# A change to a kernel

A Trainium2 kernel in Tile for eight cores. Each change is traced through the code before it is run; then its result is given, and at the end why.

## The reference

~~~python
import math
import jax, jax.numpy as jnp
from jax import lax
import numpy as np
D_MODEL = 1024
BATCH = 1
SEQ = 1024
DEPTH = 1
CHUNK = 64
N_META = 16
N_SB_HEADS = 8
SB_HEAD_DIM = 64
SB_WIDTH = N_SB_HEADS * SB_HEAD_DIM
CONV_CHANNELS = 512
CONV_KERNEL = 31
MIX_WIDTH = SB_WIDTH + CONV_CHANNELS
IN_COLS = 3 * SB_WIDTH + 2 * CONV_CHANNELS
D_FF = ((8 * D_MODEL // 3 + 255) // 256) * 256
QUERY_BLOCK = 128
EPS = 1e-6
kernel_name = "hybrid_stickbreak_conformer_conv_block"
def _rmsnorm(x, g):
    xf = x.astype(jnp.float32)
    y = xf * lax.rsqrt(jnp.mean(xf * xf, axis=-1, keepdims=True) + EPS)
    return (y * g.astype(jnp.float32)).astype(x.dtype)
def _layernorm(x, g, b):
    xf = x.astype(jnp.float32)
    mu = jnp.mean(xf, axis=-1, keepdims=True)
    var = jnp.mean(jnp.square(xf - mu), axis=-1, keepdims=True)
    y = (xf - mu) * lax.rsqrt(var + EPS)
    return (y * g.astype(jnp.float32) + b.astype(jnp.float32)).astype(x.dtype)
def _stick_breaking_attention(q, k, v):
    b, l, h, dh = q.shape
    n_blocks = -(-l // QUERY_BLOCK)
    lp = n_blocks * QUERY_BLOCK
    pad = [(0, 0), (0, lp - l), (0, 0), (0, 0)]
    q = jnp.pad(q, pad)
    k = jnp.pad(k, pad)
    v = jnp.pad(v, pad)
    scale = 1.0 / math.sqrt(dh)
    q_blocks = q.reshape(b, n_blocks, QUERY_BLOCK, h, dh).transpose(1, 0, 2, 3, 4)
    starts = jnp.arange(n_blocks, dtype=jnp.int32) * QUERY_BLOCK
    key_pos = jnp.arange(lp, dtype=jnp.int32)
    def one_block(args):
        qi, start = args
        z = jnp.einsum('bqhd,bkhd->bhqk', qi, k).astype(jnp.float32) * scale
        t = start + jnp.arange(QUERY_BLOCK, dtype=jnp.int32)
        mask = key_pos[None, :] < t[:, None]
        log_beta = jax.nn.log_sigmoid(z)
        log_1m_beta = jnp.where(mask, jax.nn.log_sigmoid(-z), 0.0)
        rev = lax.cumsum(log_1m_beta, axis=3, reverse=True)
        excl = jnp.concatenate([rev[..., 1:], jnp.zeros_like(rev[..., :1])], axis=-1)
        w = jnp.where(mask, jnp.exp(log_beta + excl), 0.0)
        return jnp.einsum('bhqk,bkhd->bqhd', w.astype(v.dtype), v)
    out = lax.map(one_block, (q_blocks, starts))
    out = out.transpose(1, 0, 2, 3, 4).reshape(b, lp, h, dh)
    return out[:, :l]
def _conformer_conv(a, gate, dw_w, dw_b, ln_g, ln_b):
    u = a * jax.nn.sigmoid(gate)
    c = u.shape[-1]
    u = lax.conv_general_dilated(
        u, dw_w.astype(u.dtype)[:, None, :], window_strides=(1,),
        padding=[(CONV_KERNEL - 1, 0)],
        dimension_numbers=('NWC', 'WIO', 'NWC'), feature_group_count=c)
    u = u + dw_b.astype(u.dtype)
    u = _layernorm(u, ln_g, ln_b)
    return jax.nn.silu(u)
def setup_float32(seed: int = 0) -> dict:
    key = jax.random.key(0)
    ks = jax.random.split(key, 16)
    f32 = jnp.float32
    nrm = lambda k, shape, s: jax.random.normal(k, shape, f32) * s
    return {
        "x": jax.random.normal(ks[0], (BATCH, SEQ, D_MODEL), f32),
        "meta_tokens": nrm(ks[1], (N_META, D_MODEL), 1.0),
        "mix_norm_g": 1.0 + nrm(ks[2], (DEPTH, D_MODEL), 0.02),
        "w_in": nrm(ks[3], (DEPTH, D_MODEL, IN_COLS), D_MODEL ** -0.5),
        "conv_dw_w": nrm(ks[4], (DEPTH, CONV_KERNEL, CONV_CHANNELS), CONV_KERNEL ** -0.5),
        "conv_dw_b": nrm(ks[5], (DEPTH, CONV_CHANNELS), 0.02),
        "conv_ln_g": 1.0 + nrm(ks[6], (DEPTH, CONV_CHANNELS), 0.02),
        "conv_ln_b": nrm(ks[7], (DEPTH, CONV_CHANNELS), 0.02),
        "w_out": nrm(ks[8], (DEPTH, MIX_WIDTH, D_MODEL), MIX_WIDTH ** -0.5),
        "ffn_norm_g": 1.0 + nrm(ks[9], (DEPTH, D_MODEL), 0.02),
        "w_gate": nrm(ks[10], (DEPTH, D_MODEL, D_FF), D_MODEL ** -0.5),
        "w_up": nrm(ks[11], (DEPTH, D_MODEL, D_FF), D_MODEL ** -0.5),
        "w_down": nrm(ks[12], (DEPTH, D_FF, D_MODEL), D_FF ** -0.5),
        "final_norm_g": 1.0 + nrm(ks[13], (D_MODEL,), 0.02),
    }
def reference_float32(x, meta_tokens, mix_norm_g, w_in, conv_dw_w, conv_dw_b, conv_ln_g, conv_ln_b,
              w_out, ffn_norm_g, w_gate, w_up, w_down, final_norm_g):
    b = x.shape[0]
    meta = jnp.broadcast_to(meta_tokens.astype(x.dtype)[None], (b, N_META, D_MODEL))
    h = jnp.concatenate([meta, x], axis=1)
    l = h.shape[1]
    for i in range(DEPTH):
        hn = _rmsnorm(h, mix_norm_g[i])
        proj = jnp.einsum('bld,dc->blc', hn, w_in[i])
        q, k, v, ca, cg = jnp.split(
            proj, [SB_WIDTH, 2 * SB_WIDTH, 3 * SB_WIDTH, 3 * SB_WIDTH + CONV_CHANNELS], axis=-1)
        heads = lambda t: t.reshape(b, l, N_SB_HEADS, SB_HEAD_DIM)
        attn = _stick_breaking_attention(heads(q), heads(k), heads(v)).reshape(b, l, SB_WIDTH)
        conv = _conformer_conv(ca, cg, conv_dw_w[i], conv_dw_b[i], conv_ln_g[i], conv_ln_b[i])
        mixed = jnp.concatenate([attn, conv], axis=-1)
        h = h + jnp.einsum('blc,cd->bld', mixed, w_out[i])
        hn = _rmsnorm(h, ffn_norm_g[i])
        g = jnp.einsum('bld,df->blf', hn, w_gate[i])
        u = jnp.einsum('bld,df->blf', hn, w_up[i])
        h = h + jnp.einsum('blf,fd->bld', jax.nn.silu(g) * u, w_down[i])
    h = _rmsnorm(h, final_norm_g)
    return h[:, N_META:]
_drawn_inputs = setup_float32
def setup_float32(seed=0):
    import zlib
    import numpy as np
    out = dict(_drawn_inputs(seed))
    spreads = {}
    factors = {'mix_norm_g': 4.137,
     'conv_dw_b': 3.813,
     'conv_ln_g': 15.863,
     'conv_ln_b': 36.056,
     'ffn_norm_g': 4.37,
     'final_norm_g': 20.543}
    for name, (base, spread) in spreads.items():
        noise = np.random.default_rng([zlib.crc32(name.encode()), seed]).standard_normal(out[name].shape)
        drawn = base * np.exp(spread * noise) if base else spread * noise
        out[name] = __import__('jax').numpy.asarray(drawn.astype(out[name].dtype))
    for name, factor in factors.items():
        out[name] = (out[name] * factor).astype(out[name].dtype)
    return out
def setup_inputs():
    return {k: jnp.asarray(v).astype(jnp.bfloat16) for k, v in setup_float32(0).items()}
def reference(**inputs):
    out = reference_float32(**{k: v.astype(jnp.float32) for k, v in inputs.items()})
    return jax.tree.map(lambda v: v.astype(jnp.bfloat16), out)
~~~

## The kernel

This version passes the check below.

~~~python
import concourse.bass as bass
import concourse.tile as tile
from concourse import mybir
from concourse.kernels.custom_comms.mesh import tile_mesh_alltoall_device
from concourse.libnrt import PhysicalAddress, get_dma_mask_from_physical
from concourse.replica_groups import logical_to_physical_core_id
BF = mybir.dt.bfloat16
F32 = mybir.dt.float32
AF = mybir.ActivationFunctionType
OP = mybir.AluOpType
GROUPS = [list(range(8))]
EPS = 1e-6
D = 1024
KT = 8
NT = 1040
FF = 2816
NEG = -1.0e30
def input_shard_spec():
    ax = ("core_a", "core_b", "hbm")
    return {
        "x": (None, ax, None),
        "conv_dw_w": (None, None, ax),
        "conv_dw_b": (None, ax),
    }
def kernel(tc, ins, outs):
    nc = tc.nc
    out = outs[0]
    x = ins["x"][0]
    meta = ins["meta_tokens"]
    SZ = 190 * 1024
    with tc.sbuf_pool(name="s", bufs=1) as sp, tc.psum_pool(name="ps", bufs=1) as psum:
        WG, WU, WD, WO = 0, 45056, 90112, 135168
        R2 = WO + 16384
        class Region:
            def __init__(self, base, end):
                self.at, self.end = base, end
            def size(self, shape, dt):
                n = 1
                for k in shape[1:]:
                    n *= k
                n *= 4 if dt == F32 else 2
                return -(-n // 32) * 32
            def tile(self, shape, dt, name):
                n = self.size(shape, dt)
                t = sp.tile(shape, dt, name=name, offset=self.at, bufs=1)
                self.at += n
                assert self.at <= self.end, (name, self.at)
                return t
            def later(self, shape, dt, name):
                at = self.at
                self.at += self.size(shape, dt)
                assert self.at <= self.end, (name, self.at)
                return lambda: sp.tile(shape, dt, name=name, offset=at, bufs=1)
            def ring(self, shape, dt, name, bufs):
                n = self.size(shape, dt)
                base = self.at
                self.at += n * bufs
                assert self.at <= self.end, (name, self.at)
                cnt = [0]
                def get():
                    i = cnt[0]
                    cnt[0] += 1
                    return sp.tile(shape, dt, name=f"{name}_{i}", offset=base + (i % bufs) * n)
                return get
        C = Region(R2, SZ)
        xown = C.tile([128, D], BF, "xown")
        ident = C.tile([128, 128], BF, "ident")
        ones = C.tile([128, 128], BF, "ones")
        mhalf = C.tile([128, 1], F32, "mhalf")
        scr = C.tile([128, 2], F32, "scr")
        gfb = C.tile([128, 8], BF, "gfb")
        gf = C.tile([128, 8], F32, "gf")
        lng = C.tile([128, 4], BF, "lng")
        lnb = C.tile([128, 4], BF, "lnb")
        lngf = C.tile([128, 4], F32, "lngf")
        lnbf = C.tile([128, 4], F32, "lnbf")
        gm = C.tile([128, KT], BF, "gm")
        glb = C.tile([128, D], BF, "glb")
        apk = C.tile([128, 4, 128], BF, "apk")
        cmx = C.tile([128, 4, 128], BF, "cmx")
        R3 = C.at
        B = Region(R3, SZ)
        A = Region(WD, WD + 45056)
        hm = [B.tile([128, 2, 128], BF, f"hm{i}") for i in range(4)]
        hall = [B.tile([128, 8, 2, 128], BF, f"hall{i}") for i in range(4)]
        win = B.tile([128, KT, 5, 64], BF, "win")
        MT = B.at
        mt = B.tile([16, D], BF, "mt")
        mxs = B.tile([16, D], BF, "mxs")
        f32ring = B.ring([128, 512], F32, "f32", 4)
        print("proj end", B.at, SZ, flush=True)
        junk = sp.tile([128, D], BF, name="junk", offset=WD + 36000)
        xs = sp.tile([128, D], BF, name="xs", offset=WD + 38048)
        qT = A.tile([128, D], BF, "qT")
        kT = A.tile([128, D], BF, "kT")
        kmt = A.tile([128, 240], BF, "kmt")
        onesp = A.tile([128, 240], BF, "onesp")
        identp = A.tile([128, 240], BF, "identp")
        tri = A.tile([128, 128], BF, "tri")
        tri16 = A.tile([128, 128], BF, "tri16")
        hmeta = A.tile([128, KT, 16], BF, "hmeta")
        nones = A.tile([128, 128], BF, "nones")
        mask = A.tile([128, 128], BF, "mask")
        vsb = A.tile([128, 8, 64], BF, "vsb")
        vm = A.tile([128, 8, 64], BF, "vm")
        vmeta = A.tile([128, 64], BF, "vmeta")
        mgs = A.tile([128, 16], F32, "mgs")
        mtg = A.tile([64, 16], F32, "mtg")
        U = A.tile([128, 15 + NT // 2], BF, "U")
        sw = A.tile([128, 16, 2, 64], BF, "sw")
        i2 = A.tile([128, 64], BF, "i2")
        dw = A.tile([31, 2, 64], BF, "dw")
        w2 = A.tile([128, 32], BF, "w2")
        dwb = A.tile([128, 1], BF, "dwb")
        dwbf = A.tile([128, 1], F32, "dwbf")
        sm = A.tile([128, 8], F32, "sm")
        sm2 = A.tile([128, 8], F32, "sm2")
        st6 = A.tile([128, 6], F32, "st6")
        mv = A.tile([128, 4], F32, "mv")
        apay = A.tile([128, 8, 64], BF, "apay")
        arecv = A.tile([128, 8, 64], BF, "arecv")
        cn = A.tile([128, 512], BF, "cn")
        make_SP = A.later([128, 4736], BF, "SP")
        make_LB = A.later([128, 4736], BF, "LB")
        make_C = A.later([128, 3840], BF, "C")
        print("att end", A.at, WD + 45056, flush=True)
        wo = sp.tile([128, KT, D], BF, name="wo", offset=WO)
        wg = sp.tile([128, KT, FF], BF, name="wg", offset=WG)
        wu = sp.tile([128, KT, FF], BF, name="wu", offset=WU)
        chunks = [(i * 512, min(512, FF - i * 512)) for i in range(6)]
        ET = mybir.EngineType
        region = tc.manual_schedule()
        region.__enter__()
        if True:
            uses = {}
            def bank(name, shape, dt, *banks):
                k = uses.get(banks, 0)
                uses[banks] = k + 1
                return psum.tile(shape, dt, name=f"{name}_{banks[0]}_{k}", offset=2048 * banks[k % len(banks)])
            qk = [bank("qk", [128, 512], F32, g) for g in range(2)]
            ccp = [bank("cc", [128, 512], F32, 2 + g) for g in range(2)]
            def rstd(dst, tmp, src, n):
                nc.gpsimd.tensor_scalar(tmp, src, EPS, None, op0=OP.add)
                nc.gpsimd.tensor_tensor(out=dst, in0=tmp, in1=mhalf[:n], op=OP.pow)
            wos = ins["w_out"][0].rearrange("(kt p) n -> p kt n", p=128)
            wgs = ins["w_gate"][0].rearrange("(kt p) n -> p kt n", p=128)
            wus = ins["w_up"][0].rearrange("(kt p) n -> p kt n", p=128)
            wlist = []
            for kt in (4, 5, 6, 7, 0, 1, 2, 3):
                wlist.append((wo[:, kt], wos[:, kt], wo[:, kt, 0:1]))
            for (o, n) in chunks:
                for dst, src in ((wg, wgs), (wu, wus)):
                    step = 4 if n < 512 else 1 if o < 1536 else 2
                    for k in range(0, KT, step):
                        wlist.append((dst[:, k : k + step, o : o + n], src[:, k : k + step, o : o + n], dst[:, k, o : o + 1]))
            wpos = [0]
            def weights(upto):
                for d, s, _ in wlist[wpos[0] : upto]:
                    nc.sync.dma_start(out=d, in_=s)
                wpos[0] = max(wpos[0], upto)
            def hold(src, copy):
                g = wlist[wpos[0]][2]
                copy(g[0 : src.shape[0]], src)
            with tc.collective(replica_groups=GROUPS, shared_outs=[h[:] for h in hall], sems=4) as cc:
                nc.sync.dma_start(out=xown[:], in_=x[:, :])
                nc.scalar.dma_start(out=mt[:], in_=meta[:, :])
                nc.scalar.dma_start(out=gm[:], in_=ins["mix_norm_g"][0].rearrange("(kt p) -> p kt", p=128), allow_slow_non_contiguous=True)
                pid = nc.sync.partition_id()
                win_src = ins["w_in"][0].rearrange("(kt p) (f e) -> p kt f e", p=128, f=5)
                def load_win(f):
                    nc.sync.dma_start(out=win[:, :, f], in_=win_src[:, :, f, bass.ds(pid * 64, 64)])
                for f in (0, 1, 3, 4):
                    load_win(f)
                nc.vector.memset(apay[:], 0.0)
                nc.vector.memset(scr[:], 0.0)
                nc.vector.memset(mhalf[:], -0.5)
                nc.vector.memset(ones[:], 1.0)
                nc.vector.memset(nones[:], -1.0)
                nc.vector.memset(mask[:], 0.0)
                nc.vector.memset(w2[:], 0.0)
                nc.vector.memset(U[:, 0:15], 0.0)
                nc.vector.memset(qT[64:128], 0.0)
                nc.vector.memset(kT[64:128], 0.0)
                nc.vector.memset(vmeta[:], 0.0)
                nc.vector.memset(kmt[:], 0.0)
                nc.vector.memset(identp[:], 0.0)
                nc.vector.memset(onesp[:], 0.0)
                nc.vector.memset(onesp[:, 112:128], -1.0)
                nc.scalar.activation(scr[:, 1:2], scr[:, 0:1], AF.Softplus)
                nc.gpsimd.memset(ident[:], 1.0)
                nc.gpsimd.affine_select(ident[:], ident[:], pattern=[[1, 128]], compare_op=OP.is_equal, fill=0.0, base=0, channel_multiplier=-1)
                for k in range(2):
                    nc.gpsimd.dma_start(out=dw[:, k], in_=ins["conv_dw_w"][0])
                dwb_src = ins["conv_dw_b"][0].rearrange("(c o) -> c o", o=1)
                nc.gpsimd.dma_start(out=dwb[0:64], in_=dwb_src, allow_slow_non_contiguous=True)
                nc.scalar.activation(junk[:, 0:576], xown[:, 0:576], AF.Square, scale=1.0 / 32.0, accum_out=sm[:, 0:1])
                nc.vector.scalar_tensor_tensor(junk[:, 576:1024], in0=xown[:, 576:1024], scalar=1.0 / 1024.0, in1=xown[:, 576:1024], op0=OP.mult, op1=OP.mult, accum_out=sm[:, 3:4])
                nc.vector.scalar_tensor_tensor(sm[:, 1:2], in0=sm[:, 0:1], scalar=EPS, in1=sm[:, 3:4], op0=OP.add, op1=OP.add)
                nc.gpsimd.tensor_tensor(out=sm[:, 2:3], in0=sm[:, 1:2], in1=mhalf[:], op=OP.pow)
                nc.scalar.activation(mxs[:], mt[:], AF.Square, scale=1.0 / 32.0, accum_out=sm2[:16, 0:1])
                warm = bank("warm", [128, 512], F32, 4)
                def warmup(n):
                    for _ in range(n):
                        nc.tensor.matmul(warm[:], lhsT=apay[:, 0:2].rearrange("p a b -> p (a b)"), rhs=apay[:].rearrange("p a b -> p (a b)"), start=True, stop=True)
                warmup(9)
                for q in range(4):
                    s = slice(q * 256, q * 256 + 256)
                    nc.vector.tensor_scalar(xs[:, s], xown[:, s], sm[:, 2:3], None, op0=OP.mult)
                for q in range(4):
                    hp = bank("hp", [128, 2, 128], BF, 6, 7)
                    for k in range(2):
                        kt = q * 2 + k
                        nc.tensor.transpose(hp[:, k], xs[:, kt * 128 : (kt + 1) * 128], ident[:])
                    (nc.vector.tensor_copy if q % 2 == 0 else nc.scalar.copy)(hm[q][:], hp[:])
                if True:
                    for q in range(4):
                        cc.remote_dma_broadcast_einops(hall[q][:].rearrange("p r k t -> p r (k t)"), hm[q][:].rearrange("p k t -> p (k t)"), remote_sem=cc.sems[q], repeat="R p f -> S p R f")
                    nc.vector.tensor_copy(win[:, 0, 2, 0:1], hm[3][:, 0, 0:1])
                    load_win(2)
                    nc.sync.dma_start(out=dwb[64:128], in_=dwb_src, allow_slow_non_contiguous=True)
                    nc.sync.dma_start(out=lng[:], in_=ins["conv_ln_g"][0].rearrange("(j p) -> p j", p=128), allow_slow_non_contiguous=True)
                    nc.sync.dma_start(out=lnb[:], in_=ins["conv_ln_b"][0].rearrange("(j p) -> p j", p=128), allow_slow_non_contiguous=True)
                    nc.sync.dma_start(out=gfb[:], in_=ins["ffn_norm_g"][0].rearrange("(kt p) -> p kt", p=128), allow_slow_non_contiguous=True)
                    weights(32)
                    warmup(8)
                    rstd(sm2[:16, 2:3], sm2[:16, 1:2], sm2[:16, 0:1], 16)
                    for f in (0, 1):
                        nc.vector.tensor_tensor(out=win[:, :, f], in0=win[:, :, f], in1=gm[:].unsqueeze(2).broadcast_to([128, KT, 64]), op=OP.mult)
                    nc.vector.tensor_scalar(mxs[:], mt[:], sm2[:16, 2:3], None, op0=OP.mult)
                    mp = bank("mp", [128, KT, 16], BF, 5)
                    for kt in range(KT):
                        nc.tensor.transpose(mp[:, kt], mxs[:, kt * 128 : (kt + 1) * 128], ident[:16, :16])
                    wt = bank("wt", [128, 32], BF, 4)
                    nc.tensor.transpose(wt[:, 0:31], dw[:].rearrange("j a c -> j (a c)"), ident[0:31, 0:31])
                    warm = bank("warm", [128, 512], F32, 7)
                    warmup(5)
                    nc.vector.tensor_copy(hmeta[:], mp[:])
                    nc.vector.tensor_copy(i2[0:64], ident[0:64, 0:64])
                    nc.vector.tensor_copy(i2[64:128], ident[64:128, 64:128])
                    nc.vector.tensor_copy(identp[:, 112:128], ident[:, 0:16])
                    nc.vector.tensor_scalar(w2[0:64, 1:32], wt[0:64, 0:31], 0.5, None, op0=OP.mult)
                    nc.vector.tensor_scalar(w2[64:128, 0:31], wt[64:128, 0:31], 0.5, None, op0=OP.mult)
                    for f in (3, 4, 2):
                        nc.vector.tensor_tensor(out=win[:, :, f], in0=win[:, :, f], in1=gm[:].unsqueeze(2).broadcast_to([128, KT, 64]), op=OP.mult)
                    nc.gpsimd.affine_select(mask[:], mask[:], pattern=[[1, 128]], compare_op=OP.is_gt, fill=NEG, base=0, channel_multiplier=-1)
                    nc.gpsimd.memset(tri[:], -1.0)
                    nc.gpsimd.affine_select(tri[:], tri[:], pattern=[[-1, 128]], compare_op=OP.is_gt, fill=0.0, base=0, channel_multiplier=1)
                    t16 = tri16[:].rearrange("p (b k) -> p b k", k=16)
                    nc.gpsimd.affine_select(t16, tri[:].rearrange("p (b k) -> p b k", k=16), pattern=[[16, 8], [0, 16]], compare_op=OP.is_ge, fill=0.0, base=15, channel_multiplier=-1)
                    for p2 in range(2):
                        st = 1 - p2
                        w2v = w2[:].rearrange("p (d two) -> p d two", two=2)[:, :, st : st + 1]
                        nc.gpsimd.tensor_tensor(
                            out=sw[:, :, p2, :],
                            in0=i2[:].unsqueeze(1).broadcast_to([128, 16, 64]),
                            in1=w2v.broadcast_to([128, 16, 64]),
                            op=OP.mult,
                        )
                    for q in range(4):
                        cc.wait_inc(cc.sems[q], 16, acquire=[hall[q][:]])
            def hseg(kt, g):
                return hall[kt // 2][:, 4 * g : 4 * g + 4, kt % 2, :]
            def htile(kt, r):
                return hall[kt // 2][:, r, kt % 2, :]
            def wcol(kt, f):
                return win[:, kt, f : f + 2].rearrange("p a b -> p (a b)")
            def mm(out_, kt, f, rhs):
                nc.tensor.matmul(out_, lhsT=wcol(kt, f), rhs=rhs, start=kt == 0, stop=kt == KT - 1)
            def gate(g, a, t, n, s0):
                nc.scalar.activation(t, g, AF.Tanh, scale=0.5)
                def mul():
                    for p in range(2):
                        nc.vector.scalar_tensor_tensor(
                            U[p * 64 : (p + 1) * 64, 15 + s0 : 15 + s0 + n // 2],
                            in0=t.rearrange("c (s two) -> c s two", two=2)[:, :, p],
                            scalar=1.0,
                            in1=a.rearrange("c (s two) -> c s two", two=2)[:, :, p],
                            op0=OP.add,
                            op1=OP.mult,
                        )
                return mul
            mq = bank("mq", [128, 3, 64], F32, 5)
            for kt in range(KT):
                mm(mq[:, 0, 0:16], kt, 0, hmeta[:, kt])
            for kt in range(KT):
                nc.tensor.matmul(mq[:16, 1, :], lhsT=hmeta[:, kt], rhs=win[:, kt, 2], start=kt == 0, stop=kt == KT - 1)
            for kt in range(KT):
                mm(mq[:, 2, 0:16], kt, 3, hmeta[:, kt])
            nc.vector.tensor_copy(kmt[0:64, 112:128], mq[64:128, 0, 0:16])
            nc.vector.tensor_copy(vmeta[:16], mq[:16, 1, :])
            nc.vector.tensor_copy(mgs[:], mq[:, 2, 0:16])
            def project_conv(g, lo, hi):
                for kt in range(lo, hi):
                    mm(ccp[g][:], kt, 3, hseg(kt, g))
            def project_qk(lo, hi):
                for g in (1, 0):
                    for kt in range(lo, hi):
                        mm(qk[g][:], kt, 0, hseg(kt, g))
            for q in range(4):
                project_qk(2 * q, 2 * q + 2)
                if q < 2:
                    for g in range(2):
                        project_conv(g, 2 * q, 2 * q + 2)
            vp = bank("vp", [128, 8, 64], F32, 7)
            def project_v(r):
                for kt in range(KT):
                    nc.tensor.matmul(vp[:, r], lhsT=htile(kt, r), rhs=win[:, kt, 2], start=kt == 0, stop=kt == KT - 1)
            vmp = bank("vmp", [128, 8, 64], F32, 6)
            for i in range(8):
                nc.tensor.matmul(vmp[:, i], lhsT=identp[:, 112 - 16 * i : 240 - 16 * i], rhs=vmeta[:], start=True, stop=True)
            for g in (1, 0):
                nc.vector.tensor_copy(kT[0:64, g * 512 : g * 512 + 512], qk[g][64:128])
                nc.scalar.copy(qT[0:64, g * 512 : g * 512 + 512], qk[g][0:64])
            nc.vector.tensor_copy(vm[:], vmp[:])
            cpay = sp.tile([64, 8, 128], BF, name="cpay", offset=MT)
            crecv = sp.tile([64, 8, 128], BF, name="crecv", offset=MT + 2048)
            SP, LB, CC = make_SP(), make_LB(), make_C()
            groups = [[(1, 7), (1, 5)], [(1, 6), (0, 2)], [(1, 4)], [(1, 3)], [(1, 2)], [(1, 1)], [(1, 0)], [(0, 3), (0, 1)], [(0, 0)], ["meta"]]
            where = {}
            for b, members in enumerate(groups):
                o = 0
                for m in members:
                    if m == "meta":
                        n = 128
                    else:
                        h, j = m
                        n = 128 * (4 * h + 4 - max(j, 4 * h))
                    where[m] = (b, o, n)
                    o += n
            def piece(t, m):
                b, o, n = where[m]
                return t[:, b * 512 + o : b * 512 + o + n]
            def width(b):
                return sum(where[m][2] for m in groups[b])
            later = {}
            at = 0
            for h in (1, 0):
                top = 4 * h + 3
                later[h, top] = piece(SP, (h, top))
                for j in reversed(range(top)):
                    n = where[h, j][2]
                    later[h, j] = CC[:, at : at + n] if (h, j) != (0, 0) else cn[:]
                    at += n
            def scores(b):
                z = bank("z", [128, 512], F32, 4, 5, 6)
                ops = []
                for m in groups[b]:
                    _, o, n = where[m]
                    if m == "meta":
                        for i in range(8):
                            ops.append((z[:, 0:128], kmt[:, 112 - 16 * i : 240 - 16 * i], qT[:, 128 * i : 128 * i + 128]))
                    else:
                        h, j = m
                        q0 = 128 * max(j, 4 * h)
                        ops.append((z[:, o : o + n], kT[:, 128 * j : 128 * j + 128], qT[:, q0 : q0 + n]))
                        if j >= 4 * h:
                            ops.append((z[:, o : o + 128], ident[:], mask[:]))
                for k, (d, l, r) in enumerate(ops):
                    nc.tensor.matmul(d, lhsT=l, rhs=r, start=k == 0, stop=k == len(ops) - 1)
                w = width(b)
                s32 = f32ring()
                nc.scalar.activation(s32[:, :w], z[:, :w], AF.Softplus, scale=0.125)
                nc.gpsimd.tensor_copy(SP[:, 512 * b : 512 * b + w], s32[:, :w])
                nc.vector.scalar_tensor_tensor(LB[:, 512 * b : 512 * b + w], in0=z[:, :w], scalar=0.125, in1=s32[:, :w], op0=OP.mult, op1=OP.subtract)
            def add_later(h, j):
                n, n1 = where[h, j][2], where[h, j + 1][2]
                s = piece(SP, (h, j))
                d = later[h, j]
                if n > n1:
                    nc.vector.tensor_copy(d[:, 0 : n - n1], s[:, 0 : n - n1])
                nc.vector.tensor_tensor(out=d[:, n - n1 : n], in0=s[:, n - n1 : n], in1=later[h, j + 1], op=OP.add)
            def weigh(b):
                p = bank("p", [128, 512], F32, 0, 1, 5, 6, 4)
                ops = []
                for m in groups[b]:
                    _, o, n = where[m]
                    d = p[:, o : o + n]
                    ops.append((d, tri16[:] if m == "meta" else tri[:], piece(SP, m)))
                    ops.append((d, ident[:], piece(LB, m)))
                    if m == "meta":
                        for i in range(8):
                            ops.append((d, onesp[:, 112 - 16 * i : 240 - 16 * i], later[i // 4, 0][:, 128 * (i % 4) : 128 * (i % 4) + 128]))
                    elif (m[0], m[1] + 1) in later:
                        s = later[m[0], m[1] + 1]
                        n1 = where[m[0], m[1] + 1][2]
                        ops.append((p[:, o + n - n1 : o + n], nones[:], s))
                for k, (d, l, r) in enumerate(ops):
                    nc.tensor.matmul(d, lhsT=l, rhs=r, start=k == 0, stop=k == len(ops) - 1)
                w = width(b)
                nc.scalar.activation(LB[:, 512 * b : 512 * b + w], p[:, :w], AF.Exp)
            def values(av, i):
                h = i // 4
                for j in range(i + 1):
                    c = 128 * (i - max(j, 4 * h))
                    nc.tensor.matmul(av[:, i], lhsT=piece(LB, (h, j))[:, c : c + 128], rhs=vsb[:, j], start=j == 0, stop=False)
                nc.tensor.matmul(av[:, i], lhsT=piece(LB, "meta"), rhs=vm[:, i], start=False, stop=True)
            def conv(cv, lo, hi):
                for d in range(lo, hi):
                    nc.tensor.matmul(cv[:], lhsT=sw[:, d].rearrange("p a b -> p (a b)"), rhs=U[:, d + 8 : d + 8 + 512], start=d == 0, stop=d == 15)
            def conv_send(cv):
                for p in range(2):
                    nc.scalar.activation(
                        cpay[:].rearrange("c r (s two) -> c (r s) two", two=2)[:, :, p],
                        cv[p * 64 : (p + 1) * 64],
                        AF.Identity,
                        bias=dwbf[p * 64 : (p + 1) * 64],
                    )
                hold(cpay[:, 0, 1:2], nc.scalar.copy)
                weights(46)
                tile_mesh_alltoall_device(tc, crecv[:], cpay[:], replica_groups=GROUPS)
            def conv_norm():
                ct = bank("ct", [128, 512], BF, 3)
                for c in range(8):
                    nc.tensor.transpose(ct[:, c * 64 : (c + 1) * 64], crecv[:, c], ident[0:64, 0:64])
                nc.vector.bn_stats(st6[:], ct[:])
                nc.vector.bn_aggr(mv[:, 0:2], st6[:])
                rstd(mv[:, 3:4], mv[:, 2:3], mv[:, 1:2], 128)
                return ct
            def conv_affine(ct):
                nc.vector.scalar_tensor_tensor(mv[:, 2:3], in0=mv[:, 0:1], scalar=-1.0, in1=mv[:, 3:4], op0=OP.mult, op1=OP.mult)
                nc.scalar.activation(cn[:], ct[:], AF.Identity, scale=mv[:, 3:4], bias=mv[:, 2:3])
            def conv_silu():
                ctb = bank("ctb", [128, 4, 128], BF, 2)
                for j in range(4):
                    nc.tensor.transpose(ctb[:, j], cn[:, j * 128 : (j + 1) * 128], ident[:])
                for j in range(4):
                    nc.scalar.activation(cmx[:, j], ctb[:, j], AF.Silu, scale=lngf[:, j : j + 1], bias=lnbf[:, j : j + 1])
            def out_residual(m):
                nc.tensor.matmul(ho[m // 4][:, m % 4], lhsT=xown[:, m * 128 : (m + 1) * 128], rhs=ident[:], start=m % 4 == 0, stop=False)
            def out_conv(m):
                hm = ho[m // 4][:, m % 4]
                cs = slice(m * 128, (m + 1) * 128)
                for j in range(4):
                    nc.tensor.matmul(hm, lhsT=wo[:, 4 + j, cs], rhs=cmx[:, j], start=False, stop=False)
            fills = [lambda kt=kt: project_conv(0, kt, kt + 1) for kt in range(4, 8)]
            fills += [lambda kt=kt: project_conv(1, kt, kt + 1) for kt in range(4, 8)]
            fills += [lambda r=r: project_v(r) for r in range(8)]
            def fill(n):
                for _ in range(n):
                    if fills:
                        fills.pop(0)()
            adds = {1: [(1, 6)], 2: [(1, 5)], 3: [(1, 4)], 4: [(1, 3)], 5: [(1, 2)], 6: [(1, 1)], 7: [(1, 0), (0, 2)], 8: [(0, 1)], 9: [(0, 0)]}
            for b in range(10):
                scores(b)
                if b:
                    for h, j in adds.get(b - 1, ()):
                        add_later(h, j)
                fill(2)
            add_later(0, 1)
            add_later(0, 0)
            fill(20)
            nc.gpsimd.tensor_copy(dwbf[:], dwb[:])
            nc.gpsimd.tensor_copy(lngf[:], lng[:])
            nc.gpsimd.tensor_copy(lnbf[:], lnb[:])
            nc.gpsimd.tensor_copy(gf[:], gfb[:])
            gate(mgs[64:128], mgs[0:64], mtg[:], 16, 0)()
            t0_, t1_ = f32ring(), f32ring()
            gate(ccp[0][64:128], ccp[0][0:64], t0_[0:64], 512, 8)()
            gate(ccp[1][64:128], ccp[1][0:64], t1_[0:64], 512, 264)()
            nc.scalar.copy(vsb[:], vp[:])
            cv = bank("cv", [128, 512], F32, 2)
            for b in range(4):
                weigh(b)
            conv(cv, 0, 16)
            conv_send(cv)
            for b in (4, 5, 6, 9, 7, 8):
                weigh(b)
            nc.scalar.activation(scr[:, 1:2], scr[:, 0:1], AF.Silu)
            av = bank("av", [128, 8, 64], F32, 7)
            for i in (7, 6, 5, 4, 3, 2, 1, 0):
                values(av, i)
            nc.vector.tensor_copy(apay[:], av[:])
            hold(apay[:, 0, 0:1], nc.vector.tensor_copy)
            tile_mesh_alltoall_device(tc, arecv[:], apay[:], replica_groups=GROUPS)
            ho = [bank("ho", [128, 4, 128], F32, 5 + i) for i in range(2)]
            for m in range(8):
                out_residual(m)
            ct = conv_norm()
            conv_affine(ct)
            conv_silu()
            for m in range(8):
                out_conv(m)
            ap = bank("ap", [128, 4, 128], BF, 0)
            for j in range(4):
                nc.tensor.transpose(ap[:, j], arecv[:, 2 * j : 2 * j + 2].rearrange("p a b -> p (a b)"), ident[:])
            nc.vector.tensor_copy(apk[:], ap[:])
            weights(len(wlist))
            F = Region(R3, SZ)
            hT = F.tile([128, 8, 128], BF, "hT")
            hTr = F.tile([128, 8, 128], BF, "hTr")
            sq = F.tile([128, 8, 128], BF, "sq")
            aT = F.tile([128, 22, 128], BF, "aT")
            oL = F.tile([128, 512], BF, "oL")
            oR = F.tile([128, 512], BF, "oR")
            t0 = F.tile([128, 512], F32, "t0")
            junk2 = F.tile([128, 512], BF, "junk2")
            ms = F.tile([128, 4], F32, "ms")
            ms3 = F.tile([128, 6], F32, "ms3")
            rs = F.tile([128, 128], F32, "rs")
            re = F.tile([128, 128], F32, "re")
            idf = F.tile([128, 128], F32, "idf")
            gr = F.ring([128, 4, 128], F32, "gs", 2)
            slr = F.ring([128, 4, 128], F32, "sl", 2)
            ur = F.ring([128, 4, 128], F32, "us", 2)
            for m in range(8):
                hm = ho[m // 4][:, m % 4]
                for j in range(4):
                    nc.tensor.matmul(hm, lhsT=wo[:, j, m * 128 : (m + 1) * 128], rhs=apk[:, j], start=False, stop=j == 3 and m % 4 == 3)
                if m % 4 == 3:
                    nc.vector.tensor_tensor(out=hT[:, m - 3 : m + 1], in0=ho[m // 4][:], in1=gf[:, m - 3 : m + 1].unsqueeze(2).broadcast_to([128, 4, 128]), op=OP.mult)
                    nc.scalar.activation(sq[:, m - 3 : m + 1], ho[m // 4][:], AF.Square, scale=1.0 / 32.0)
                    nc.scalar.copy(hTr[:, m - 3 : m + 1], ho[m // 4][:])
        if True:
            wd = sp.tile([128, 22, D], BF, name="wd", offset=WD)
            wds = ins["w_down"][0].rearrange("(f p) n -> p f n", p=128)
            nc.sync.dma_start(out=glb[:], in_=ins["final_norm_g"].rearrange("(o n) -> o n", o=1).broadcast_to([128, D]))
            for i in range(2):
                s = slice(i * 512, (i + 1) * 512)
                for f in range(0, 22, 2):
                    nc.sync.dma_start(out=wd[:, f : f + 2, s], in_=wds[:, f : f + 2, s])
            def up(ci):
                o, n = chunks[ci]
                nf = n // 128
                g = bank("g", [128, 4, 128], F32, 2, 3)
                u = bank("u", [128, 4, 128], F32, 0, 1)
                for kt in range(KT):
                    for f in range(nf):
                        nc.tensor.matmul(g[:, f], lhsT=wg[:, kt, o + f * 128 : o + f * 128 + 128], rhs=hT[:, kt], start=kt == 0 and f == 0, stop=kt == KT - 1 and f == nf - 1)
                if ci == 0:
                    ss = bank("ss", [128, 2, 128], F32, 4)
                    for m in range(8):
                        nc.tensor.matmul(ss[:, 0, 0:1], lhsT=sq[:, m], rhs=ones[:, 0:1], start=m == 0, stop=m == 7)
                    nc.vector.tensor_scalar(ms[:, 2:3], ss[:, 0, 0:1], EPS, None, op0=OP.add)
                    nc.gpsimd.tensor_tensor(out=ms[:, 3:4], in0=ms[:, 2:3], in1=mhalf[:], op=OP.pow)
                    nc.vector.tensor_copy(re[:], ms[:, 3:4].broadcast_to([128, 128]))
                    nc.vector.tensor_copy(idf[:], ident[:])
                for kt in range(KT):
                    for f in range(nf):
                        nc.tensor.matmul(u[:, f], lhsT=wu[:, kt, o + f * 128 : o + f * 128 + 128], rhs=hT[:, kt], start=kt == 0 and f == 0, stop=kt == KT - 1 and f == nf - 1)
                if ci == 0:
                    nc.tensor.matmul(ss[:, 1], lhsT=re[:], rhs=idf[:], start=True, stop=True)
                    nc.vector.tensor_copy(rs[:], ss[:, 1])
                gs, sl, us = gr(), slr(), ur()
                rb = rs[:].unsqueeze(1).broadcast_to([128, nf, 128])
                nc.vector.tensor_tensor(out=gs[:, :nf], in0=g[:, :nf], in1=rb, op=OP.mult)
                nc.scalar.activation(sl[:, :nf], gs[:, :nf], AF.Silu)
                nc.vector.tensor_tensor(out=us[:, :nf], in0=u[:, :nf], in1=rb, op=OP.mult)
                nc.vector.tensor_tensor(out=aT[:, ci * 4 : ci * 4 + nf], in0=us[:, :nf], in1=sl[:, :nf], op=OP.mult)
            for ci in range(6):
                up(ci)
            root = nc.partition_id(engines=[ET.SP, ET.Activation])
            dn = [bank("dn", [128, 512], F32, 5 + i) for i in range(2)]
            for i in range(2):
                for m in range(4):
                    nc.tensor.matmul(dn[i][:, m * 128 : (m + 1) * 128], lhsT=hTr[:, i * 4 + m], rhs=ident[:], start=m == 0, stop=False)
                for f in range(22):
                    nc.tensor.matmul(dn[i][:], lhsT=aT[:, f], rhs=wd[:, f, i * 512 : (i + 1) * 512], start=False, stop=f == 21)
                nc.scalar.activation(junk2[:], dn[i][:], AF.Square, scale=1.0 / 32.0, accum_out=ms3[:, i : i + 1])
                if i == 0:
                    nc.vector.tensor_tensor(out=t0[:], in0=dn[0][:], in1=glb[:, 0:512], op=OP.mult)
            nc.vector.scalar_tensor_tensor(ms3[:, 2:3], in0=ms3[:, 0:1], scalar=EPS, in1=ms3[:, 1:2], op0=OP.add, op1=OP.add)
            nc.gpsimd.tensor_tensor(out=ms3[:, 3:4], in0=ms3[:, 2:3], in1=mhalf[:], op=OP.pow)
            nc.vector.tensor_scalar(oL[:], t0[:], ms3[:, 3:4], None, op0=OP.mult)
            nc.vector.scalar_tensor_tensor(oR[:], in0=dn[1][:], scalar=ms3[:, 3:4], in1=glb[:, 512:1024], op0=OP.mult, op1=OP.mult)
            nc.sync.dma_start(out=out[0, 0:128, 0:512], in_=oL[:])
            nc.scalar.dma_start(out=out[0, 0:128, 512:1024], in_=oR[:])
            parts = [oL, oR]
            every = [sp.tile([128, 7, 512], BF, name=f"every{i}", offset=WO + 7168 * i) for i in range(2)]
            with tc.collective(replica_groups=GROUPS, shared_outs=[e[:] for e in every], sems=14) as cc:
                for arm in tc.SwitchCoreId([mybir.EngineType.Pool], n=128):
                    rank = arm.logical % 8
                    first = arm.logical - rank
                    to = logical_to_physical_core_id(first, arm.node_id_4)
                    if rank:
                        pa = PhysicalAddress.from_phys(to, node_id=arm.node_id_4)
                        for i in range(2):
                            cc.remote_dma(
                                every[i][:, rank - 1],
                                parts[i][:],
                                remote_sem=cc.sems[i * 7 + rank - 1],
                                pid=pa.pnc,
                                routing_id=pa.rid,
                                dma_engine_mask=get_dma_mask_from_physical(int(arm) % 128, to),
                            )
                    else:
                        cc.wait_entry_barrier(synchronizes=[e[:] for e in every])
                        for i in range(2):
                            for r in range(1, 8):
                                src = logical_to_physical_core_id(first + r, arm.node_id_4)
                                n = bin(get_dma_mask_from_physical(src, to)).count("1")
                                cc.wait_inc(cc.sems[i * 7 + r - 1], n, acquire=[every[i][:, r - 1]])
            with tc.If(root == 0):
                for i in range(2):
                    for r in range(1, 8):
                        eng = nc.sync if r % 2 else nc.scalar
                        eng.dma_start(out=out[0, r * 128 : (r + 1) * 128, i * 512 : (i + 1) * 512], in_=every[i][:, r - 1])
            region.__exit__(None, None, None)
~~~

## The check

Each version is built for the chip and then run in the instruction-level simulator with its race detector on. The run must end, and the outputs must be finite and agree with the reference within bounds. A version can fail by a data race, a semaphore race, a deadlock, NaN or inf, wrong values, a read of memory that it has not written, or a refusal by the build. The simulator fills memory that was never written with NaN and refuses most reads of bytes that still belong to an earlier tile. Tile gives a tile its slot at its first write; tiles of one tag take their slots in the order in which the code first writes them, while other ready work may be reordered; a deadlock over slots is found when the kernel is built. The race detector takes semaphore waits and drains, with what follows from them, as order. Queue order serves between TensorE's matmuls and transposes, except in the row-tile case below; on another engine it does not order a compute instruction's write after an earlier compute instruction's read, whatever the distance. It also counts as data races, when nothing orders them, two engines on one PSUM bank and 32-partition quadrant, reads included; two matmuls from different row tiles of one tiling mode into one bank and quadrant; and two Pool instructions in which different Q7 cores both read or both write the same 16 partitions, the cores being counted from each operand's start partition. A wait on an engine's compute instruction covers its earlier compute instructions. Most reads of SBUF or PSUM bytes last written under another tensor's name are refused, padding included.

## Change 1, to the kernel above

~~~diff
--- before.py
+++ after.py
@@ -186,7 +186,7 @@
                 nc.vector.memset(identp[:], 0.0)
                 nc.vector.memset(onesp[:], 0.0)
                 nc.vector.memset(onesp[:, 112:128], -1.0)
-                nc.scalar.activation(scr[:, 1:2], scr[:, 0:1], AF.Softplus)
+                nc.scalar.activation(scr[:, 1:2], scr[:, 0:1], AF.Tanh)
                 nc.gpsimd.memset(ident[:], 1.0)
                 nc.gpsimd.affine_select(ident[:], ident[:], pattern=[[1, 128]], compare_op=OP.is_equal, fill=0.0, base=0, channel_multiplier=-1)
                 for k in range(2):
@@ -198,6 +198,7 @@
                 nc.vector.scalar_tensor_tensor(sm[:, 1:2], in0=sm[:, 0:1], scalar=EPS, in1=sm[:, 3:4], op0=OP.add, op1=OP.add)
                 nc.gpsimd.tensor_tensor(out=sm[:, 2:3], in0=sm[:, 1:2], in1=mhalf[:], op=OP.pow)
                 nc.scalar.activation(mxs[:], mt[:], AF.Square, scale=1.0 / 32.0, accum_out=sm2[:16, 0:1])
+                rstd(sm2[:16, 2:3], sm2[:16, 1:2], sm2[:16, 0:1], 16)
                 warm = bank("warm", [128, 512], F32, 4)
                 def warmup(n):
                     for _ in range(n):
@@ -222,25 +223,22 @@
                     nc.sync.dma_start(out=lnb[:], in_=ins["conv_ln_b"][0].rearrange("(j p) -> p j", p=128), allow_slow_non_contiguous=True)
                     nc.sync.dma_start(out=gfb[:], in_=ins["ffn_norm_g"][0].rearrange("(kt p) -> p kt", p=128), allow_slow_non_contiguous=True)
                     weights(32)
-                    warmup(8)
-                    rstd(sm2[:16, 2:3], sm2[:16, 1:2], sm2[:16, 0:1], 16)
+                    warmup(6)
+                    nc.scalar.mul(mxs[:], mt[:], sm2[:16, 2:3])
                     for f in (0, 1):
                         nc.vector.tensor_tensor(out=win[:, :, f], in0=win[:, :, f], in1=gm[:].unsqueeze(2).broadcast_to([128, KT, 64]), op=OP.mult)
-                    nc.vector.tensor_scalar(mxs[:], mt[:], sm2[:16, 2:3], None, op0=OP.mult)
                     mp = bank("mp", [128, KT, 16], BF, 5)
                     for kt in range(KT):
                         nc.tensor.transpose(mp[:, kt], mxs[:, kt * 128 : (kt + 1) * 128], ident[:16, :16])
                     wt = bank("wt", [128, 32], BF, 4)
                     nc.tensor.transpose(wt[:, 0:31], dw[:].rearrange("j a c -> j (a c)"), ident[0:31, 0:31])
-                    warm = bank("warm", [128, 512], F32, 7)
-                    warmup(5)
                     nc.vector.tensor_copy(hmeta[:], mp[:])
                     nc.vector.tensor_copy(i2[0:64], ident[0:64, 0:64])
                     nc.vector.tensor_copy(i2[64:128], ident[64:128, 64:128])
                     nc.vector.tensor_copy(identp[:, 112:128], ident[:, 0:16])
                     nc.vector.tensor_scalar(w2[0:64, 1:32], wt[0:64, 0:31], 0.5, None, op0=OP.mult)
                     nc.vector.tensor_scalar(w2[64:128, 0:31], wt[64:128, 0:31], 0.5, None, op0=OP.mult)
-                    for f in (3, 4, 2):
+                    for f in (3, 4):
                         nc.vector.tensor_tensor(out=win[:, :, f], in0=win[:, :, f], in1=gm[:].unsqueeze(2).broadcast_to([128, KT, 64]), op=OP.mult)
                     nc.gpsimd.affine_select(mask[:], mask[:], pattern=[[1, 128]], compare_op=OP.is_gt, fill=NEG, base=0, channel_multiplier=-1)
                     nc.gpsimd.memset(tri[:], -1.0)
@@ -279,16 +277,6 @@
                             op1=OP.mult,
                         )
                 return mul
-            mq = bank("mq", [128, 3, 64], F32, 5)
-            for kt in range(KT):
-                mm(mq[:, 0, 0:16], kt, 0, hmeta[:, kt])
-            for kt in range(KT):
-                nc.tensor.matmul(mq[:16, 1, :], lhsT=hmeta[:, kt], rhs=win[:, kt, 2], start=kt == 0, stop=kt == KT - 1)
-            for kt in range(KT):
-                mm(mq[:, 2, 0:16], kt, 3, hmeta[:, kt])
-            nc.vector.tensor_copy(kmt[0:64, 112:128], mq[64:128, 0, 0:16])
-            nc.vector.tensor_copy(vmeta[:16], mq[:16, 1, :])
-            nc.vector.tensor_copy(mgs[:], mq[:, 2, 0:16])
             def project_conv(g, lo, hi):
                 for kt in range(lo, hi):
                     mm(ccp[g][:], kt, 3, hseg(kt, g))
@@ -296,22 +284,38 @@
                 for g in (1, 0):
                     for kt in range(lo, hi):
                         mm(qk[g][:], kt, 0, hseg(kt, g))
+            mq = bank("mq", [128, 3, 64], F32, 5)
             for q in range(4):
+                for g in range(2):
+                    if q == 3:
+                        project_conv(g, 2 * q, 2 * q + 2)
                 project_qk(2 * q, 2 * q + 2)
-                if q < 2:
-                    for g in range(2):
+                if q == 0:
+                    for kt in range(KT):
+                        mm(mq[:, 0, 0:16], kt, 0, hmeta[:, kt])
+                    for kt in range(KT):
+                        mm(mq[:, 2, 0:16], kt, 3, hmeta[:, kt])
+                for g in range(2):
+                    if q < 3:
                         project_conv(g, 2 * q, 2 * q + 2)
+            nc.vector.tensor_copy(kmt[0:64, 112:128], mq[64:128, 0, 0:16])
+            nc.vector.tensor_copy(mgs[:], mq[:, 2, 0:16])
+            nc.vector.tensor_tensor(out=win[:, :, 2], in0=win[:, :, 2], in1=gm[:].unsqueeze(2).broadcast_to([128, KT, 64]), op=OP.mult)
+            mul_m = gate(mgs[64:128], mgs[0:64], mtg[:], 16, 0)
+            t0_, t1_ = f32ring(), f32ring()
+            mul_0 = gate(ccp[0][64:128], ccp[0][0:64], t0_[0:64], 512, 8)
+            mul_1 = gate(ccp[1][64:128], ccp[1][0:64], t1_[0:64], 512, 264)
+            nc.scalar.activation(scr[:, 1:2], scr[:, 0:1], AF.Softplus)
+            mul_m()
+            mul_0()
             vp = bank("vp", [128, 8, 64], F32, 7)
             def project_v(r):
                 for kt in range(KT):
                     nc.tensor.matmul(vp[:, r], lhsT=htile(kt, r), rhs=win[:, kt, 2], start=kt == 0, stop=kt == KT - 1)
-            vmp = bank("vmp", [128, 8, 64], F32, 6)
-            for i in range(8):
-                nc.tensor.matmul(vmp[:, i], lhsT=identp[:, 112 - 16 * i : 240 - 16 * i], rhs=vmeta[:], start=True, stop=True)
             for g in (1, 0):
                 nc.vector.tensor_copy(kT[0:64, g * 512 : g * 512 + 512], qk[g][64:128])
                 nc.scalar.copy(qT[0:64, g * 512 : g * 512 + 512], qk[g][0:64])
-            nc.vector.tensor_copy(vm[:], vmp[:])
+            mul_1()
             cpay = sp.tile([64, 8, 128], BF, name="cpay", offset=MT)
             crecv = sp.tile([64, 8, 128], BF, name="crecv", offset=MT + 2048)
             SP, LB, CC = make_SP(), make_LB(), make_C()
@@ -405,8 +409,7 @@
                         AF.Identity,
                         bias=dwbf[p * 64 : (p + 1) * 64],
                     )
-                hold(cpay[:, 0, 1:2], nc.scalar.copy)
-                weights(46)
+                weights(50)
                 tile_mesh_alltoall_device(tc, crecv[:], cpay[:], replica_groups=GROUPS)
             def conv_norm():
                 ct = bank("ct", [128, 512], BF, 3)
@@ -423,8 +426,11 @@
                 ctb = bank("ctb", [128, 4, 128], BF, 2)
                 for j in range(4):
                     nc.tensor.transpose(ctb[:, j], cn[:, j * 128 : (j + 1) * 128], ident[:])
+                y, th = f32ring(), f32ring()
                 for j in range(4):
-                    nc.scalar.activation(cmx[:, j], ctb[:, j], AF.Silu, scale=lngf[:, j : j + 1], bias=lnbf[:, j : j + 1])
+                    nc.vector.tensor_scalar(y[:, j * 128 : (j + 1) * 128], ctb[:, j], lngf[:, j : j + 1], lnbf[:, j : j + 1], op0=OP.mult, op1=OP.add)
+                nc.scalar.activation(th[:], y[:], AF.Tanh)
+                nc.vector.scalar_tensor_tensor(cmx[:].rearrange("p a b -> p (a b)"), in0=th[:], scalar=1.0, in1=y[:], op0=OP.add, op1=OP.mult)
             def out_residual(m):
                 nc.tensor.matmul(ho[m // 4][:, m % 4], lhsT=xown[:, m * 128 : (m + 1) * 128], rhs=ident[:], start=m % 4 == 0, stop=False)
             def out_conv(m):
@@ -432,9 +438,9 @@
                 cs = slice(m * 128, (m + 1) * 128)
                 for j in range(4):
                     nc.tensor.matmul(hm, lhsT=wo[:, 4 + j, cs], rhs=cmx[:, j], start=False, stop=False)
-            fills = [lambda kt=kt: project_conv(0, kt, kt + 1) for kt in range(4, 8)]
-            fills += [lambda kt=kt: project_conv(1, kt, kt + 1) for kt in range(4, 8)]
-            fills += [lambda r=r: project_v(r) for r in range(8)]
+            cv = bank("cv", [128, 512], F32, 2)
+            fills = [lambda r=r: project_v(r) for r in range(8)]
+            fills += [lambda d=d: conv(cv, d, d + 1) for d in range(16)]
             def fill(n):
                 for _ in range(n):
                     if fills:
@@ -445,26 +451,34 @@
                 if b:
                     for h, j in adds.get(b - 1, ()):
                         add_later(h, j)
-                fill(2)
+                fill(1)
             add_later(0, 1)
             add_later(0, 0)
             fill(20)
             nc.gpsimd.tensor_copy(dwbf[:], dwb[:])
-            nc.gpsimd.tensor_copy(lngf[:], lng[:])
-            nc.gpsimd.tensor_copy(lnbf[:], lnb[:])
+            nc.gpsimd.tensor_scalar(lngf[:], lng[:], 0.5, None, op0=OP.mult)
+            nc.gpsimd.tensor_scalar(lnbf[:], lnb[:], 0.5, None, op0=OP.mult)
             nc.gpsimd.tensor_copy(gf[:], gfb[:])
-            gate(mgs[64:128], mgs[0:64], mtg[:], 16, 0)()
-            t0_, t1_ = f32ring(), f32ring()
-            gate(ccp[0][64:128], ccp[0][0:64], t0_[0:64], 512, 8)()
-            gate(ccp[1][64:128], ccp[1][0:64], t1_[0:64], 512, 264)()
+            conv_send(cv)
+            mv_ = bank("mv", [128, 64], F32, 3)
+            for kt in range(KT):
+                nc.tensor.matmul(mv_[:16], lhsT=hmeta[:, kt], rhs=win[:, kt, 2], start=kt == 0, stop=kt == KT - 1)
+            nc.vector.tensor_copy(vmeta[:16], mv_[:16])
+            nc.scalar.activation(scr[:, 1:2], scr[:, 0:1], AF.Exp)
             nc.scalar.copy(vsb[:], vp[:])
-            cv = bank("cv", [128, 512], F32, 2)
-            for b in range(4):
+            for b in range(3):
                 weigh(b)
-            conv(cv, 0, 16)
-            conv_send(cv)
-            for b in (4, 5, 6, 9, 7, 8):
+            vmp = bank("vmp", [128, 8, 64], F32, 3)
+            for i in range(8):
+                nc.tensor.matmul(vmp[:, i], lhsT=identp[:, 112 - 16 * i : 240 - 16 * i], rhs=vmeta[:], start=True, stop=True)
+            nc.vector.tensor_copy(vm[:], vmp[:])
+            for b in (3, 4, 5, 6):
                 weigh(b)
+            ct = conv_norm()
+            conv_affine(ct)
+            for b in (9, 7, 8):
+                weigh(b)
+            conv_silu()
             nc.scalar.activation(scr[:, 1:2], scr[:, 0:1], AF.Silu)
             av = bank("av", [128, 8, 64], F32, 7)
             for i in (7, 6, 5, 4, 3, 2, 1, 0):
@@ -475,9 +489,6 @@
             ho = [bank("ho", [128, 4, 128], F32, 5 + i) for i in range(2)]
             for m in range(8):
                 out_residual(m)
-            ct = conv_norm()
-            conv_affine(ct)
-            conv_silu()
             for m in range(8):
                 out_conv(m)
             ap = bank("ap", [128, 4, 128], BF, 0)
~~~

### Trace

1. The hunks, in order.
 - The `scr` warm-up activation becomes Tanh, and the meta `rstd` on `sm2` moves up.
 - `warmup(6)` replaces 8, `nc.scalar.mul` replaces the vector scaling of `mxs`, the bank 7 warm-up goes, and gm scaling of win column 2 leaves the loop.
 - The `mq` block moves into the `q == 0` trip and loses its column 1 group. All of `ccp` is projected in the q loop.
 - The gates on `mgs` and `ccp`, with `t0_, t1_`, move before the scores. `vmp` leaves bank 6.
 - `hold(cpay...)` goes and `weights(46)` becomes `weights(50)`.
 - `conv_silu` becomes tanh arithmetic on two `f32ring` tiles.
 - `cv` (bank 2) is taken before the scores. `fills` holds 8 project_v and 16 conv steps.
 - `lngf`, `lnbf` are halved. `conv_send` precedes the weighs. `mv_` and `vmp` use bank 3.
 - `conv_norm` and `conv_affine` sit before `weigh(9)`, and `conv_silu` after `weigh(8)`.

2. Meta scaling. `rstd(sm2[:16, 2:3], ...)` comes after the Square whose `accum_out` is `sm2[:16, 0:1]`, and `mhalf` was set earlier. `nc.scalar.mul(mxs[:], mt[:], sm2[:16, 2:3])` takes a per-partition scale, which the Trainium skill gives ACTIVATE as a [P, 1] pointer operand. The transposes into `mp` follow it. Closed by Tile's read-after-write on `mxs`.

3. Is win column 2 scaled before use? Its first readers are `project_v` in the fills and the `mv_` matmuls; the single `tensor_tensor` on `win[:, :, 2]` stands before both. `wcol(kt, 0)` spans columns 0 and 1, `wcol(kt, 3)` columns 3 and 4, so nothing else reads column 2. It is scaled once.

4. Accumulation groups. q = 0: qk kt 0, 1, then `mq[:, 0]` kt 0..7, `mq[:, 2]` kt 0..7, then cc kt 0, 1. q = 2: qk 4, 5, then cc 4, 5. q = 3: cc 6, 7 first, then qk 6, 7. Each group starts at kt 0 and stops at kt 7, in its own bank (0, 1, 2, 3). In bank 5 the start of `mq[:, 2]` clears written bits, but `mq[:, 0]` is already complete and its data stays. `mq[:, 1]` is neither written nor read.

5. Gates and conv. `U` is filled over 15..23, 23..279 and 279..535; `conv` at d = 15 reads 23..535. `mul_1()` stands before the scores, so all three writes precede conv. Fills: trips b = 0..7 pop project_v(0..7), b = 8 and 9 pop conv d = 0, 1, and `fill(20)` pops the remaining 14, ending at d = 15 with stop. `cv` takes bank 2 after `cc_2_0`, last read by `mul_0`. Complete.

6. Ring slots. `t0_, t1_` are tiles 0, 1; scores use 2..11; `y, th` are 12, 13, slots 0 and 1, last held by tiles 8 and 9 (scores 6 and 7), whose readers are traced earlier. The score trip that takes slot 0 is b = 2, after `mul_0`. No stale slot.

7. Bank 3 order: `cc_3_0`, `mv_3_1`, `vmp_3_2`, `ct_3_3`. Each earlier tile's reader (mul_1, the vmeta copy, the vm copy) is traced before the next tile's first write. `vmeta` has rows 16 to 127 zeroed by the memset and rows 0 to 15 copied from `mv_` before the `vmp` matmuls.

8. Weights. With `wpos` 50, the later `hold(apay...)` uses `wlist[50]`: 8 wo, 16 for each of chunks 0 and 1 make 40, so entry 50 is wu, k = 2, o = 1024. It is written one column wide and then overwritten by `weights(len(wlist))`. `wg` and `wu` end at byte 90112, where `WD` begins, so 46 to 49 issued early touch no attention tile. Dropping the hold loses only a delay.

9. The tanh form: with halved gain and bias, y = v/2 and (1 + tanh y)·y = v·sigmoid(v). Operands are SBUF fp32 plus one PSUM input `ctb`; legal and equal to Silu.

10. Does moving `conv_affine` ahead of `weigh(9)` disturb anything? It writes `cn[:]`. Another use of `cn` exists: `later[h, j] = CC[:, at : at + n] if (h, j) != (0, 0) else cn[:]`. So `later[0, 0]` is `cn`, the 512-column sum of softplus values, written by `add_later(0, 0)` after the score loop.

11. Who reads it? Group 9 is `["meta"]`. In `weigh(9)`, `ops.append((d, onesp[...], later[i // 4, 0][:, 128 * (i % 4) : ...]))` for i = 0..3 reads `later[0, 0]`, all 512 columns of `cn`. Group 8, (0, 0), reads `later[0, 1]`, which lies in `CC`, so it is not affected.

12. New order by trace: `add_later(0, 0)` writes cn; weighs 0..6 never read it; `conv_norm`; `conv_affine(ct)` writes `cn` with the layer-normed conv output; then `for b in (9, 7, 8)` begins with `weigh(9)`, which reads it. Tile's tracking follows that order, so the matmul waits for the activation and then reads LN values. No race, but the wrong contents, on every schedule and every core. The later `conv_silu` still reads the right cn.

13. Size of the error. For queries in blocks 0..3 the meta log-weight should lose the sum of softplus over all 128·(up to 4) earlier keys, with scores of order 17 in spread: for most queries a large negative number and a weight near zero. It instead loses the signed sum of 128 LN values of one conv channel, of order ten or more either way. About half the columns then get a positive exponent, and Exp yields weights far above 1 that multiply `vm`. Attention for the first 512 of the 1024 stacked queries is ruined for many rows, and `w_out` mixes all heads into the residual.

14. Could it be inf instead? Exponents of several tens stay below fp32's limit for almost all columns; an extreme column might push a Square to inf, after which the power −0.5 gives 0 and the row ends finite. Inf is possible, finite wrong rows are certain.

15. Order on the engines: Tile places the waits for the moved collective. The PE waits at `ct` for `crecv`, whose senders need only earlier work, so no cycle shows.

16. Forecast: the build and run should end, with output far from the reference because `cn` is overwritten before `weigh(9)` reads it as `later[0, 0]`. Wrong values rank first as certain; inf on the way ranks second as merely possible.

Verdict before the run: it gives wrong values (chance of passing: 4 in 100).

### Result

The version produced NaN or inf.

~~~text
concourse.bass_interp.WorkerFailure: Worker process crashed during simulation: 1 (exit code 1), 2 (exit code 1), 3 (exit code 1), 4 (exit code 1)
Worker 1 raised bass_rust.NonfiniteError: dt.float32@ho_5_2_767_set:[[512, 128], [1, 512]]_acted has 517 nonfinite elements, 0.78887939453125%
(The other workers' errors are in this exception's `raised`, and on stderr.)
~~~

## Trying a fix

Steps 10 to 12 found it. The 517 nonfinite of 65,536 in worker 1's `ho_5_2_767` are likely the inf of step 14: one token across 512 features, plus 5. Its `Exp` took layer-normed `cn` for `later[0, 0]`; `weigh(9)` must precede `conv_affine(ct)`.

~~~diff
--- before.py
+++ after.py
@@ -473,9 +473,9 @@
                 nc.tensor.matmul(vmp[:, i], lhsT=identp[:, 112 - 16 * i : 240 - 16 * i], rhs=vmeta[:], start=True, stop=True)
             nc.vector.tensor_copy(vm[:], vmp[:])
-            for b in (3, 4, 5, 6):
+            for b in (3, 4, 5, 6, 9):
                 weigh(b)
             ct = conv_norm()
             conv_affine(ct)
-            for b in (9, 7, 8):
+            for b in (7, 8):
                 weigh(b)
             conv_silu()
~~~

`weigh(9)` now reads the softplus sums in `cn` before `conv_affine(ct)` rewrites it, and Tile makes that write wait. Groups 7 and 8 read only `CC`. The order of the weighs and of their PSUM banks stays the same, and no space is added. The remaining risk is a second fault in the moved gates, bank 3 tiles or tanh form that the nonfinite values hid; none shows in the code. Chance of passing: 89 in 100.

The patched version passed the check.

The run confirms that the patched order passes every check, though the patched version was not run on a chip. It cures the fault and gives up only the place of `conv_norm()` and `conv_affine(ct)` ahead of `weigh(9)`; both still stand ahead of `weigh(7)` and `weigh(8)`. The forecast's "read only `CC`" is false as worded: groups 7 and 8 also read `SP` and `LB`, and only their later sum lies in `CC`. The 512 and 5 split is not proven. Another place is a separate tile for `later[0, 0]`, if space allows.

## Why change 1 failed

Tile keeps a read behind a write of the same bytes that is traced before it, so the read gets the newer contents. The code makes `cn[:]` the home of one later sum through `if (h, j) != (0, 0) else cn[:]`. Before the change, `conv_norm` and `conv_affine` were traced after all ten weighs, so every read of that sum came first.

Exp need not overflow for a nonfinite value. `AF.Square, scale=1.0 / 32.0` overflows fp32 once |ho| passes about 5.9e20, roughly an exponent of 48. That the message names this reader is likely, not shown. An exponent past about 88 would make `LB` inf, and, if the run went on, the zero rows of `vm` would turn that into NaN for the same column of the seven other query blocks. Blocks 0 to 3 alone would fit the smaller exponent, if the four failing workers are those blocks.

On a chip the same order gives the same wrong weights, so a chip is harmed too.

The trace in hindsight. Steps 10 to 12 found the cause; the outcome was misjudged in steps 13, 14 and 16. Step 14 said "exponents of several tens stay below fp32's limit" and ranked inf as only possible, because the row "ends finite". It named the Square, but worked out no limit for it and looked to the end of the row. Step 16 expected the run to end, and the run stopped.

The printed `nc.scalar.activation(sq[:, m - 3 : m + 1], ho[m // 4][:], AF.Square, scale=1.0 / 32.0)` cuts the usable exponent from about 88 to about 48. The run stops at a nonfinite value on the way, so a later power of −0.5 rescues nothing.

The conv values of a channel share the sum of its filter's weights, so "of order ten or more" leaves out the likely long tail over 512 columns on each of eight heads.

Step 13's "about half the columns" is also too high, since `LB` and the `tri16` term only lower the exponent. The pass of the patched version shows no second fault.

To carry over. When a change moves a write earlier past other work, list every alias of the written buffer, here `cn` as `later[0, 0]`. If the wrong read feeds an Exp, follow its size through the later squares before choosing between wrong values and inf.
